# A change to a kernel

A Trainium2 kernel in Tile. Each change is traced through the code before it is run; then its result is given, and at the end why.

## The inputs

From the reference program:

~~~python
D_MODEL = 1024
BATCH = 1
SEQ = 1024
DEPTH = 1
HEAD_DIM = 64
ATTN_WIDTH = D_MODEL // 2
N_ATTN_HEADS = ATTN_WIDTH // HEAD_DIM
REC_WIDTH = D_MODEL - ATTN_WIDTH
REC_BLOCKS = 8
REC_BLOCK = REC_WIDTH // REC_BLOCKS
MIX_WIDTH = ATTN_WIDTH + REC_WIDTH
IN_WIDTH = 3 * ATTN_WIDTH + 2 * REC_WIDTH
REC_CONV = 4
LRU_C = 8.0
D_FF = 3 * D_MODEL
FFN_CONV = 3
WINDOW_DILATIONS = ((128, 1), (512, 4), (2048, 16))
BLOCK = 128
ROPE_THETA = 10000.0
EPS = 1e-6
NEG_INF = -1e30
kernel_name = "hybrid_dilated_attn_rglru_convffn"
_first_inputs = setup_inputs
_narrow_inputs = setup_inputs
~~~

The reference program's inputs, by name, type and shape:

~~~text
x: float32 [1, 1024, 1024]
positions: int32 [1, 1024]
g_mix: float32 [1, 1024]
w_in: float32 [1, 1024, 2560]
q_norm_g: float32 [1, 64]
k_norm_g: float32 [1, 64]
rec_conv_w: float32 [1, 4, 512]
rec_conv_b: float32 [1, 512]
w_rg: float32 [1, 8, 64, 64]
b_rg: float32 [1, 8, 64]
w_ig: float32 [1, 8, 64, 64]
b_ig: float32 [1, 8, 64]
lru_lambda: float32 [1, 512]
g_attn_out: float32 [1, 512]
g_rec_out: float32 [1, 512]
w_out: float32 [1, 1024, 1024]
g_ffn: float32 [1, 1024]
w_up: float32 [1, 1024, 6144]
ffn_conv_w: float32 [1, 3, 6144]
ffn_conv_b: float32 [1, 6144]
w_down: float32 [1, 3072, 1024]
~~~

## The kernel

This version passes the check below.

~~~python
from contextlib import ExitStack
import concourse.bass as bass
import concourse.tile as tile
from concourse import mybir
from concourse._compat import with_exitstack
F32 = mybir.dt.float32
F32R = mybir.dt.float32r
I32 = mybir.dt.int32
AF = mybir.ActivationFunctionType
OP = mybir.AluOpType
AX = mybir.AxisListType
PSUM = bass.MemoryType.PSUM
P = 128
S = 1024
D = 1024
NK = D // P
NT = S // P
H = 8
HD = 64
W = 512
DFF = 3072
NF = DFF // P
EPS = 1e-6
MAGIC = 12582912.0
INV2PI = 0.15915494309189535
PI2_1 = 6.28125
PI2_2 = 0.0019350051879882812
PI2_3 = 3.019916050561733e-07
PI = 3.1415925
E1 = 2.718281828459045
V_GMIX, V_GFFN, V_GATT, V_GREC = 0, 8, 16, 20
V_RCW, V_RCB, V_BRG, V_BIG, V_LAM = 24, 40, 44, 48, 52
V_FCW, V_FCB = 56, 200
NVEC = 248
NW2 = 9
NRAW = 3
C_MASK, C_MID, C_ID, C_ONE, C_SEL, C_BLK, C_FREQ = 0, 512, 640, 768, 896, 1024, 1028
NCST = 1060
@with_exitstack
def layer_kernel(ctx, tc, xT, xP, pos, vec, qkg, cst, w_in, w_rg, w_ig, w_out, w_up, w_down, out):
    nc = tc.nc
    V, A, G, T = nc.vector, nc.scalar, nc.gpsimd, nc.tensor
    def pool(name, side="left", space=bass.MemoryType.SB):
        st = ctx.enter_context(ExitStack())
        p = st.enter_context(tc.tile_pool(name=name, bufs=1, space=space, side=side, reuse_waits="tile"))
        return p, st
    cp, _ = pool("cp")
    sp, _ = pool("sp")
    pw, _ = pool("pw")
    py, _ = pool("py")
    dr = ctx.enter_context(tc.tile_pool(name="dr", bufs=1, space=bass.MemoryType.DRAM))
    pr, pr_close = pool("pr", "right")
    pa, pa_close = pool("pa", "right")
    pk, pk_close = pool("pk")
    ps, ps_close = pool("psA", space=PSUM)
    cur = [ps]
    nmm = [3]
    def big(p, tag, bufs, dt=F32):
        return p.tile([P, S], dt, name=tag, tag=tag, bufs=bufs)
    nw2 = [0]
    attn = [False]
    def w2():
        nw2[0] += 1
        second = nw2[0] % NW2 >= NW2 - 2 and not attn[0]
        t = pw.tile([P, 2, W], F32R, name="w2", tag="w2b" if second else "w2", bufs=2 if second else NW2 - 2)
        return t[:, 0, :], t[:, 1, :]
    def stg():
        return pw.tile([P, 2, W], F32R, name="stg", tag="stg", bufs=2)
    def mm(name="mm"):
        return cur[0].tile([P, S], F32, name=name, tag="mm", bufs=nmm[0])
    def sm(name="sm"):
        return cur[0].tile([P, W], F32, name=name, tag="sm", bufs=2)
    def cols(n, name, bufs=2):
        return sp.tile([P, n], F32, name=name, tag=name, bufs=bufs)
    def load_piece(src):
        raw = pw.tile([P, W], F32, name="raw", tag="raw", bufs=NRAW)
        nc.sync.dma_start(out=raw, in_=src)
        return raw
    def split_piece(raw, get=None):
        hi, lo = get or w2()
        A.activation(hi, raw, AF.Copy)
        V.tensor_tensor(lo, raw, hi.bitcast(F32), op=OP.subtract)
        return hi, lo
    def mm3(dst, wh, wl, xh, xl, first, last):
        T.matmul(dst, wh, xh, start=first, stop=False)
        T.matmul(dst, wh, xl, start=False, stop=False)
        T.matmul(dst, wl, xh, start=False, stop=last)
    CH = [slice(0, 512), slice(512, 1024)]
    def blocked(x):
        return x.rearrange("p (q r i) -> p q r i", r=4, i=32)
    def natural(x):
        return x.rearrange("p (q i r) -> p q r i", r=4, i=32)
    vecs = cp.tile([P, NVEC], F32, name="vecs")
    consts = cp.tile([P, NCST], F32, name="consts")
    qkgs = cp.tile([P, 2 * HD], F32, name="qkgs")
    posi = cp.tile([P, NT], I32, name="posi")
    mask = consts[:, C_MASK:C_MASK + 4 * P]
    mmid = consts[:, C_MID:C_MID + P]
    sel = consts[:, C_SEL:C_SEL + P]
    blk = consts[:, C_BLK:C_BLK + 4]
    ident = consts[:, C_ID:C_ID + P]
    ones = consts[:, C_ONE:C_ONE + P]
    freq = consts[:, C_FREQ:C_FREQ + 32]
    def vc(base, i):
        return vecs[:, base + i:base + i + 1]
    mh = cp.tile([P, 1], F32, name="mh")
    V.memset(mh, -0.5)
    warm = cp.tile([P, 1], F32, name="warm")
    A.activation(warm, mh, AF.Tanh)
    nc.sync.dma_start(out=vecs, in_=vec)
    def win_src(k, g):
        return w_in[k * P:(k + 1) * P, g * W:(g + 1) * W]
    xraw, wraw = [], []
    def load_x(k):
        x = big(pa, "xr", 4) if k < 4 else big(pr, "cv", 5)
        src = xP[k * P:(k + 1) * P, :]
        if k == 0:
            nc.sync.dma_start(out=x[:, CH[0]], in_=src[:, CH[0]])
            wraw.append(load_piece(win_src(k, 3)))
            nc.sync.dma_start(out=x[:, CH[1]], in_=src[:, CH[1]])
        else:
            nc.sync.dma_start(out=x, in_=src)
            wraw.append(load_piece(win_src(k, 3)))
        xraw.append(x)
    for k in range(4):
        load_x(k)
    nc.sync.dma_start(out=consts, in_=cst)
    nc.sync.dma_start(out=qkgs, in_=qkg)
    nc.sync.dma_start(out=posi, in_=pos)
    def rstd_cols(src, n, scale, name, bufs=2):
        ms = cols(n, name + "_m", bufs)
        V.tensor_scalar(ms, src, scale, EPS, op0=OP.mult, op1=OP.add)
        r = cols(n, name, bufs)
        G.tensor_tensor(r, ms, mh.to_broadcast([P, n]), op=OP.pow)
        return r
    def stat_cols(s2, p=None):
        p = sm("stat") if p is None else p
        for t in range(NT):
            T.matmul(p[:, t:t + 1], s2[:, t * P:(t + 1) * P], ones[:, 0:1], start=True, stop=True)
        return p
    def dg_tile():
        return cp.tile([P, W], F32, name="dg", tag="dg", bufs=2)
    def rows_of(r, dst, get=None):
        for c in range(2):
            dg = dg_tile()
            V.tensor_tensor(dg.rearrange("p (t j) -> p t j", j=P), ident.unsqueeze(1).to_broadcast([P, 4, P]),
                            r[:, c * 4:(c + 1) * 4].unsqueeze(2).to_broadcast([P, 4, P]), op=OP.mult)
            p = (get or sm)("rows")
            T.matmul(p, ones, dg, start=True, stop=True)
            A.activation(dst[:, CH[c]], p, AF.Copy)
    s2 = big(pa, "ga", 4)
    xh = [pk.tile([P, S], F32R, name=f"xh{k}") for k in range(NK)]
    xl = [pk.tile([P, S], F32R, name=f"xl{k}") for k in range(NK)]
    wxr, wgr = [], []
    xr01 = [mm("xr0"), mm("xr1")]
    for k in range(NK):
        x = xraw[k]
        cs = CH if k == 0 else [slice(0, S)]
        for i, c in enumerate(cs):
            A.activation(xh[k][:, c], x[:, c], AF.Copy, scale=vc(V_GMIX, k))
            if i == 0:
                wxr.append(split_piece(wraw[k]))
            V.scalar_tensor_tensor(xl[k][:, c], x[:, c], vc(V_GMIX, k), xh[k][:, c].bitcast(F32),
                                   op0=OP.mult, op1=OP.subtract)
        if k + 4 < NK:
            load_x(k + 4)
        for c in range(2):
            for f in range(2):
                mm3(xr01[f][:, CH[c]], wxr[k][0][:, f * P:(f + 1) * P], wxr[k][1][:, f * P:(f + 1) * P],
                    xh[k][:, CH[c]], xl[k][:, CH[c]], k == 0, k == NK - 1)
    for k in range(NK):
        if k == 0:
            A.activation(s2, xraw[k], AF.Square)
        else:
            sq = big(pa, "ga", 4)
            A.activation(sq, xraw[k], AF.Square)
            G.tensor_tensor(s2, s2, sq, op=OP.add)
    def proj_f(w, f, name):
        p = mm(name)
        for k in range(NK):
            for c in range(2):
                mm3(p[:, CH[c]], w[k][0][:, f * P:(f + 1) * P], w[k][1][:, f * P:(f + 1) * P],
                    xh[k][:, CH[c]], xl[k][:, CH[c]], k == 0, k == NK - 1)
        return p
    def rope_tables():
        n = NT * 32
        wk = big(pa, "ga", 4)
        ang, kf, r, c = (wk[:, i * n:(i + 1) * n] for i in range(4))
        posf = cols(NT, "posf", 1)
        V.tensor_copy(posf, posi)
        a3 = ang.rearrange("p (t j) -> p t j", j=32)
        V.tensor_tensor(a3, posf.unsqueeze(2).to_broadcast([P, NT, 32]),
                        freq.unsqueeze(1).to_broadcast([P, NT, 32]), op=OP.mult)
        V.tensor_scalar(kf, ang, INV2PI, MAGIC, op0=OP.mult, op1=OP.add)
        V.tensor_scalar(kf, kf, MAGIC, None, op0=OP.subtract)
        V.scalar_tensor_tensor(r, kf, -PI2_1, ang, op0=OP.mult, op1=OP.add)
        V.scalar_tensor_tensor(r, kf, -PI2_2, r, op0=OP.mult, op1=OP.add)
        V.scalar_tensor_tensor(r, kf, -PI2_3, r, op0=OP.mult, op1=OP.add)
        V.tensor_scalar(r, r, PI, -PI, op0=OP.min, op1=OP.max)
        V.scalar_tensor_tensor(c, r, -1.0, r, op0=OP.mult, op1=OP.max)
        V.tensor_scalar(c, c, -1.0, PI / 2, op0=OP.mult, op1=OP.add)
        A.activation(ang, r, AF.Sin)
        A.activation(kf, c, AF.Sin)
        sin3 = ang.rearrange("p (t j) -> p t j", j=32)
        cos3 = kf.rearrange("p (t j) -> p t j", j=32)
        gs = cols(4 * HD, "gs", 1)
        V.tensor_scalar(gs[:, 0:64], qkgs[:, 0:64], -0.125, None, op0=OP.mult)
        V.tensor_copy(gs[:, 64:128], qkgs[:, 64:128])
        V.tensor_scalar(gs[:, 128:256], gs[:, 0:128], -1.0, None, op0=OP.mult)
        tabs = []
        for i in range(2):
            t = big(pa, "ga", 4)
            ta = t[:, 0:512].rearrange("p (t j) -> p t j", j=HD)
            tb = t[:, 512:1024].rearrange("p (t j) -> p t j", j=HD)
            def gb(o):
                return gs[:, o:o + 32].unsqueeze(1).to_broadcast([P, NT, 32])
            V.tensor_tensor(ta[:, :, 0:32], cos3, gb(i * 64), op=OP.mult)
            V.tensor_tensor(ta[:, :, 32:64], cos3, gb(i * 64 + 32), op=OP.mult)
            V.tensor_tensor(tb[:, :, 0:32], sin3, gb(128 + i * 64 + 32), op=OP.mult)
            V.tensor_tensor(tb[:, :, 32:64], sin3, gb(i * 64), op=OP.mult)
            tabs.append((ta, tb))
        return tabs
    gws = []
    for i, wsrc in enumerate((w_rg, w_ig)):
        gw = pw.tile([P, 4, P], F32, name="raw", tag="raw", bufs=NRAW)
        V.memset(gw, 0.0)
        for par in range(2):
            nc.scalar.dma_start(out=gw[par * 64:(par + 1) * 64, :, par * 64:(par + 1) * 64],
                                in_=wsrc[par::2].rearrange("n c d -> c n d"))
        gh, gl_ = (x.rearrange("p (f c) -> p f c", c=P) for x in (lambda t: (t[:, 0, :], t[:, 1, :]))(stg()))
        A.activation(gh, gw, AF.Copy)
        V.tensor_tensor(gl_, gw, gh.bitcast(F32), op=OP.subtract)
        gws.append((gh, gl_))
    pstat = stat_cols(s2)
    rcol = rstd_cols(pstat[:, 0:NT], NT, 1.0 / D, "rcol", 1)
    xr_ps = [xr01[0], xr01[1], proj_f(wxr, 2, "xr2")]
    rB = big(pa, "ga", 4)
    rows_of(rcol, rB)
    lam = vecs[:, V_LAM:V_LAM + 4]
    spt = cols(4, "spt", 1)
    e1 = cols(4, "e1", 1)
    z = cols(4, "z", 1)
    z2 = cols(4, "z2", 1)
    base = cp.tile([P, 1], F32, name="base")
    V.memset(base, E1)
    V.scalar_tensor_tensor(z, lam, -1.0, lam, op0=OP.mult, op1=OP.min)
    G.tensor_tensor(e1, base.to_broadcast([P, 4]), z, op=OP.pow)
    V.tensor_scalar(z, e1, 2.0, None, op0=OP.add)
    V.reciprocal(z, z)
    V.tensor_tensor(z, z, e1, op=OP.mult)
    V.tensor_tensor(z2, z, z, op=OP.mult)
    V.tensor_scalar(spt, z2, 1.0 / 17, 1.0 / 15, op0=OP.mult, op1=OP.add)
    for q in (13, 11, 9, 7, 5, 3, 1):
        V.tensor_tensor(spt, spt, z2, op=OP.mult)
        V.tensor_scalar(spt, spt, 1.0 / q, None, op0=OP.add)
    V.tensor_tensor(spt, spt, z, op=OP.mult)
    V.tensor_scalar(z, lam, -1.0, 0.0, op0=OP.mult, op1=OP.max)
    V.scalar_tensor_tensor(spt, spt, 2.0, z, op0=OP.mult, op1=OP.add)
    V.tensor_scalar(spt, spt, 2.0, None, op0=OP.mult)
    hb = cols(8, "hb", 1)
    V.tensor_scalar(hb, vecs[:, V_BRG:V_BRG + 8], 0.5, None, op0=OP.mult)
    ns4 = cols(4, "ns4", 1)
    V.tensor_scalar(ns4, spt, -2.0, None, op0=OP.mult)
    xs = [None] * 4
    xc = [None] * 4
    gl = [None] * 4
    late = [None] * 4
    def rec_evac(f, p):
        xs[f] = big(pa, "xr", 4)
        if f == 0:
            y = big(pr, "cv", 5)
            A.activation(y, p, AF.Copy)
            p = y
        V.tensor_tensor(natural(xs[f]), blocked(p), blocked(rB), op=OP.mult)
    def rec_conv(f):
        x, y = xs[f], big(pr, "cv", 5)
        A.activation(y, x, AF.Identity, bias=vc(V_RCB, f), scale=vc(V_RCW, 3 * 4 + f))
        for j in (1, 2, 3):
            V.scalar_tensor_tensor(y[:, j:], x[:, 0:S - j], vc(V_RCW, (3 - j) * 4 + f), y[:, j:],
                                   op0=OP.mult, op1=OP.add)
        hi, lo = big(pr, "cv", 5, F32R), big(pr, "cv", 5, F32R)
        A.activation(hi, y, AF.Copy)
        V.tensor_tensor(lo, y, hi.bitcast(F32), op=OP.subtract)
        xc[f] = (y, hi, lo)
    def rec_gates(f):
        y, hi, lo = xc[f]
        th = []
        for i in range(2):
            p = mm("gate")
            for c in range(2):
                mm3(p[:, CH[c]], gws[i][0][:, f, :], gws[i][1][:, f, :], hi[:, CH[c]], lo[:, CH[c]], True, True)
            t = big(pr, "lt", 3)
            A.activation(t, p, AF.Tanh, bias=hb[:, i * 4 + f:i * 4 + f + 1], scale=0.5)
            th.append(t)
        t, ti = th
        e = big(pr, "lt", 3)
        A.activation(e, t, AF.Exp, bias=ns4[:, f:f + 1], scale=ns4[:, f:f + 1])
        A.activation(t, t, AF.Tanh, bias=spt[:, f:f + 1], scale=spt[:, f:f + 1])
        A.activation(e, e, AF.Copy, bias=0.5, scale=0.5)
        V.scalar_tensor_tensor(ti, ti, 1.0, y, op0=OP.add, op1=OP.mult)
        V.tensor_tensor(e, e, t, op=OP.mult)
        A.activation(t, e, AF.Copy, bias=1.0, scale=-2.0)
        V.scalar_tensor_tensor(e, e, 1.0, e, op0=OP.subtract, op1=OP.mult)
        late[f] = (t, ti, e)
    def rec_scan(f):
        t, ti, e = late[f]
        A.activation(e, e, AF.Sqrt, scale=-1.0)
        V.tensor_tensor(ti, ti, e, op=OP.mult)
        V.tensor_tensor_scan(e, t, ti, 0.0, op0=OP.mult, op1=OP.add)
        A.activation(gl[f], gl[f], AF.Gelu_apprx_tanh)
        G.tensor_tensor(gl[f], gl[f], e, op=OP.mult)
    def gr_evac(f, p):
        g = big(py, "gl", 4)
        V.tensor_tensor(natural(g), blocked(p), blocked(rB), op=OP.mult)
        gl[f] = g
    def rec_norm():
        s2r = big(pr, "cv", 5)
        A.activation(s2r, gl[0], AF.Square)
        for f in range(1, 4):
            sq = big(pr, "cv", 5)
            A.activation(sq, gl[f], AF.Square)
            G.tensor_tensor(s2r, s2r, sq, op=OP.add)
        pst = stat_cols(s2r)
        rr = rstd_cols(pst[:, 0:NT], NT, 1.0 / 512, "rrec", 1)
        rrB = big(pr, "cv", 5)
        rows_of(rr, rrB)
        for f in range(4):
            V.scalar_tensor_tensor(gl[f], gl[f], vc(V_GREC, f), rrB, op0=OP.mult, op1=OP.mult)
    def pieces(g):
        return [split_piece(load_piece(win_src(k, g))) for k in range(NK)]
    def proj_t(w, tp, name):
        p = mm(name)
        for k in range(NK):
            for j in range(2):
                ts = slice((2 * tp + j) * P, (2 * tp + j + 1) * P)
                o = p[:, CH[j]]
                T.matmul(o, xh[k][:, ts], w[k][0], start=k == 0, stop=False)
                T.matmul(o, xl[k][:, ts], w[k][0], start=False, stop=False)
                T.matmul(o, xh[k][:, ts], w[k][1], start=False, stop=k == NK - 1)
        return p
    def qk_norm_rope(p, tp, tab, last=False):
        y, sq = big(pa, "xr", 4), big(pa, "ga", 4)
        for j in range(2):
            A.activation(y[:, CH[j]], p[:, CH[j]], AF.Copy, scale=rcol[:, 2 * tp + j:2 * tp + j + 1])
        A.activation(sq, y, AF.Square)
        y3 = y.rearrange("p (h d) -> p h d", d=HD)
        ss = cols(16, "ss")
        V.tensor_reduce(out=ss, in_=sq.rearrange("p (h d) -> p h d", d=HD), axis=AX.X, op=OP.add)
        r = rstd_cols(ss, 16, 1.0 / HD, "qkr")
        V.tensor_tensor(y3, y3, r.unsqueeze(2).to_broadcast([P, 16, HD]), op=OP.mult)
        ta, tb = tab
        for j in range(2):
            t = 2 * tp + j
            yj = y3[:, j * H:(j + 1) * H, :]
            sj = sq.rearrange("p (h d) -> p h d", d=HD)[:, j * H:(j + 1) * H, :]
            for a, b in ((0, 32), (32, 0)):
                V.tensor_tensor(sj[:, :, a:a + 32], yj[:, :, b:b + 32],
                                tb[:, t:t + 1, a:a + 32].to_broadcast([P, H, 32]), op=OP.mult)
            V.tensor_tensor(yj, yj, ta[:, t:t + 1, :].to_broadcast([P, H, HD]), op=OP.mult)
        (V if last else G).tensor_tensor(y, y, sq, op=OP.add)
        return y
    stores = {n: [dr.tile([P, 2, S], F32R, name=f"{n}{f}") for f in range(4)] for n in "kq"}
    def to_feature(ys, half, name):
        for f in range(4):
            p = sm("tr")
            for j in range(4):
                T.transpose(p[:, j * P:(j + 1) * P], ys[j // 2][:, (j % 2) * W + f * P:(j % 2) * W + (f + 1) * P], ident)
            st = stg()
            A.activation(st[:, 0, :], p, AF.Copy)
            V.tensor_tensor(st[:, 1, :], p, st[:, 0, :].bitcast(F32), op=OP.subtract)
            nc.gpsimd.dma_start(out=stores[name][f][:, :, CH[half]], in_=st)
    vs = []
    def v_evac(p, t):
        v = big(pr, "cv" if t < 5 else "lt", 5 if t < 5 else 3, F32R).rearrange("p (h d) -> p h d", d=P)
        r = rcol[:, t:t + 1]
        pv_ = p.rearrange("p (h d) -> p h d", d=HD)
        A.activation(v[:, :, 0:HD], pv_, AF.Copy, scale=r)
        V.scalar_tensor_tensor(v[:, :, HD:P], pv_, r, v[:, :, 0:HD].bitcast(F32), op0=OP.mult, op1=OP.subtract)
        vs.append(v)
    wgr = pieces(4)
    for f in range(3):
        rec_evac(f, xr_ps[f])
    rec_conv(0)
    rec_evac(3, proj_f(wxr, 3, "xr3"))
    gr_evac(0, proj_f(wgr, 0, "gr"))
    rec_conv(1)
    rec_gates(0)
    tabs = rope_tables()
    gr_evac(1, proj_f(wgr, 1, "gr"))
    rec_scan(0)
    rec_conv(2)
    gr_evac(2, proj_f(wgr, 2, "gr"))
    rec_gates(1)
    rec_scan(1)
    rec_conv(3)
    wk = pieces(1)
    gr_evac(3, proj_f(wgr, 3, "gr"))
    rec_gates(2)
    rec_scan(2)
    ys = [qk_norm_rope(proj_t(wk, 0, "k"), 0, tabs[1])]
    rec_gates(3)
    rec_scan(3)
    ys.append(qk_norm_rope(proj_t(wk, 1, "k"), 1, tabs[1]))
    p = proj_t(wk, 2, "k")
    rec_norm()
    to_feature(ys, 0, "k")
    ys = [qk_norm_rope(p, 2, tabs[1])]
    wq = pieces(0)
    ys.append(qk_norm_rope(proj_t(wk, 3, "k"), 3, tabs[1]))
    p = proj_t(wq, 0, "q")
    to_feature(ys, 1, "k")
    ys = [qk_norm_rope(p, 0, tabs[0])]
    ys.append(qk_norm_rope(proj_t(wq, 1, "q"), 1, tabs[0]))
    p = proj_t(wq, 2, "q")
    to_feature(ys, 0, "q")
    ys = [qk_norm_rope(p, 2, tabs[0])]
    wv = pieces(2)
    ys.append(qk_norm_rope(proj_t(wq, 3, "q"), 3, tabs[0], True))
    p = proj_t(wv, 0, "v")
    for t in range(2):
        v_evac(p[:, CH[t]], t)
    to_feature(ys, 1, "q")
    p = proj_t(wv, 1, "v")
    for t in range(2):
        v_evac(p[:, CH[t]], 2 + t)
    ps_close.close()
    pa_close.close()
    attn[0] = True
    pq, pq_close = pool("pq", "right")
    pb, psb_close = pool("psB", space=PSUM)
    def split_big(src, hi, lo, g=None, eng=None):
        if g is None:
            A.activation(hi, src, AF.Copy)
            (eng or V).tensor_tensor(lo, src, hi.bitcast(F32), op=OP.subtract)
        else:
            A.activation(hi, src, AF.Copy, scale=g)
            V.scalar_tensor_tensor(lo, src, g, hi.bitcast(F32), op0=OP.mult, op1=OP.subtract)
    mixr = []
    x2d = [dr.tile([P, S], F32, name=f"x2d{d}") for d in range(8)]
    def wo_load(d, c):
        return split_piece(load_piece(w_out[d, :, c * W:(c + 1) * W]))
    def wo_mm(p, c, w, mix):
        for f in range(4):
            q = slice(f * P, (f + 1) * P)
            mm3(p, w[0][:, q], w[1][:, q], mix[f][0][:, CH[c]], mix[f][1][:, CH[c]], f == 0, f == 3)
    fill = {}
    def wo_tile():
        return pb.tile([P, W], F32, name="wo", tag="wo", bufs=1)
    def filler(n):
        d, c = divmod(n, 2)
        if c == 0:
            x = big(py, "gl", 4)
            nc.sync.dma_start(out=x, in_=xT[d * P:(d + 1) * P, :])
            fill[d] = (x, split_piece(load_piece(w_out[d, :, W:2 * W])))
        x, w = fill[d]
        p = wo_tile()
        wo_mm(p, c, w, mixr)
        V.tensor_tensor(x[:, CH[c]], x[:, CH[c]], p, op=OP.add)
        if c == 1:
            nc.sync.dma_start(out=x2d[d], in_=x)
    def stacks(h):
        f, r = h // 2, slice((h % 2) * 64, (h % 2 + 1) * 64)
        qs, kd, kl = (big(pb_ if h % 2 else pq, "so" if h % 2 else "se", 3, F32R) for _ in range(3))
        nc.gpsimd.dma_start(out=qs[0:64, :], in_=stores["q"][f][r, 0, :])
        nc.gpsimd.dma_start(out=kd[0:64, :], in_=stores["k"][f][r, 0, :])
        nc.gpsimd.dma_start(out=kd[64:128, :], in_=stores["k"][f][r, 0, :])
        nc.gpsimd.dma_start(out=qs[64:128, :], in_=stores["q"][f][r, 1, :])
        nc.gpsimd.dma_start(out=kl[0:64, :], in_=stores["k"][f][r, 1, :])
        return qs, kd, kl
    def tp_tile():
        return pb.tile([P, W], F32, name="t", tag="t", bufs=3)
    def swap_in(src):
        x = cols(16, "sx", 3)
        V.tensor_tensor(x.rearrange("p (c b) -> p c b", b=4), src.unsqueeze(2).to_broadcast([P, 4, 4]),
                        blk.unsqueeze(1).to_broadcast([P, 4, 4]), op=OP.mult)
        return x
    def swap_mm(x):
        p = tp_tile()
        T.matmul(p[:, 0:16], sel, x, start=True, stop=True)
        return p
    def swap_out(p):
        y = cols(16, "sy", 3)
        V.tensor_tensor(y.rearrange("p (c b) -> p c b", b=4), p[:, 0:16].rearrange("p (c b) -> p c b", b=4),
                        blk.unsqueeze(2).to_broadcast([P, 4, 4]), op=OP.mult)
        d = cols(4, "sd", 6)
        V.tensor_reduce(out=d, in_=y.rearrange("p (c b) -> p b c", b=4), axis=AX.X, op=OP.add)
        return d
    K0 = [0, 0, 0, 0, 3, 4, 4, 4]
    UNITS = [None, (0, 1), (2,), (3,), (4, 5), (6,), (7,)]
    GROUPS = [[(q, 0) for q in range(4)], [(q, 1) for q in range(1, 4)], [(2, 2), (3, 2), (3, 3), (4, 3)],
              [(q, 4) for q in range(4, 8)], [(q, 5) for q in range(5, 8)], [(6, 6), (7, 6), (7, 7)],
              [(None, r) for r in range(4)]]
    sts, hd, ls, af, s2a, mixa = {}, {}, [None] * 4, [None] * 4, [], []
    def head_start(h):
        if h % 2 == 0:
            ls[h // 2] = cols(16, "l")
        qm = pw.tile([P, W], F32R, name="qm", tag="raw", bufs=NRAW)
        (A.copy if h < 3 else G.tensor_copy)(qm.rearrange("p (r q i) -> p q r i", r=4, i=32), blocked(sts[h][0][:, CH[1]]))
        hd[h] = {"loc": {}, "nm": cols(8, "nm", 3), "nmm": cols(4, "nmm", 3), "lm": cols(4, "lm", 3), "qm": qm}
    def score(h, u):
        d = hd[h]
        qs, kd, kl = sts[h]
        p = pb.tile([P, W], F32, name="s", tag="s", bufs=2)
        if u == 0:
            for r in range(4):
                c = slice(r * P, (r + 1) * P)
                q = d["qm"][:, c]
                T.matmul(p[:, c], q, blocked(kd[:, CH[0]])[:, :, r, :], start=True, stop=False)
                T.matmul(p[:, c], q[0:64], blocked(kl[0:64, CH[0]])[:, :, r, :], start=False, stop=True)
        else:
            c0 = 0
            for qb in UNITS[u]:
                q, k = slice(qb * P, (qb + 1) * P), slice(K0[qb] * P, (qb + 1) * P)
                n = k.stop - k.start
                T.matmul(p[:, c0:c0 + n], qs[:, q], kd[:, k], start=True, stop=False)
                T.matmul(p[:, c0:c0 + n], qs[0:64, q], kl[0:64, k], start=False, stop=True)
                c0 += n
        d["s", u] = p
    def mask_min(h, u):
        d = hd[h]
        p = d.pop(("s", u))
        x = pq.tile([P, W], F32, name="p", tag="pmid" if u == 0 else "p", bufs=2 if u == 0 else 6)
        if u == 0:
            d["pm"] = x
            for r in range(4):
                c = slice(r * P, (r + 1) * P)
                V.tensor_tensor_reduce(out=x[:, c], in0=p[:, c], in1=mmid, scale=1.0, scalar=3e38,
                                       op0=OP.add, op1=OP.min, accum_out=d["nmm"][:, r:r + 1])
            return
        c0 = 0
        for qb in UNITS[u]:
            n = (qb + 1 - K0[qb]) * P
            V.tensor_tensor_reduce(out=x[:, c0:c0 + n], in0=p[:, c0:c0 + n], in1=mask[:, 4 * P - n:4 * P], scale=1.0,
                                   scalar=3e38, op0=OP.add, op1=OP.min, accum_out=d["nm"][:, qb:qb + 1])
            d["loc"][qb] = (x, c0, n)
            c0 += n
    def all_min(h, u):
        if u >= 4:
            d = hd[h]
            q0, q1 = UNITS[u][0], UNITS[u][-1] + 1
            V.tensor_tensor(d["nm"][:, q0:q1], d["nm"][:, q0:q1], d["nmb"][:, q0 - 4:q1 - 4], op=OP.min)
    def row_exp(h, u):
        d = hd[h]
        for qb in UNITS[u]:
            x, c0, n = d["loc"][qb]
            i = qb * 2 + h % 2
            A.activation(x[:, c0:c0 + n], x[:, c0:c0 + n], AF.Exp, bias=d["nm"][:, qb:qb + 1], scale=-1.0,
                         accum_out=ls[h // 2][:, i:i + 1])
    def mid_exp(h, r):
        d = hd[h]
        c = slice(r * P, (r + 1) * P)
        A.activation(d["pm"][:, c], d["pm"][:, c], AF.Exp, bias=d["nmc"][:, r:r + 1], scale=-1.0,
                     accum_out=d["lm"][:, r:r + 1])
    def turn(h, g):
        d = hd[h]
        p = tp_tile()
        for n, (q, k) in enumerate(GROUPS[g]):
            x, c0 = (d["pm"], k * P) if q is None else (d["loc"][q][0], d["loc"][q][1] + (k - K0[q]) * P)
            T.transpose(p[:, n * P:(n + 1) * P], x[:, c0:c0 + P], ident)
        d["t", g] = p
    def p_hi(h, g):
        d, n = hd[h], len(GROUPS[g]) * P
        d["x", g] = w2()
        A.activation(d["x", g][0][:, 0:n], d["t", g][:, 0:n], AF.Copy)
    def p_lo(h, g):
        d, n = hd[h], len(GROUPS[g]) * P
        hi, lo = d["x", g]
        V.tensor_tensor(lo[:, 0:n], d.pop(("t", g))[:, 0:n], hi[:, 0:n].bitcast(F32), op=OP.subtract)
    def p_v(h, g):
        d = hd[h]
        def pv(k, g, a, n, c0, first=False, last=False):
            for m in range(2):
                T.matmul(d["o"][:, c0:c0 + n], vs[k][:, h, :], d["x", g][m][:, a:a + n],
                         start=first and m == 0, stop=last and m == 1)
        if g in (0, 3):
            d["o"] = pb.tile([P, W], F32, name="o", tag="o", bufs=2)
        if g == 0:
            pv(0, 0, 0, 512, 0, first=True)
        elif g == 1:
            pv(1, 1, 0, 384, 128)
        elif g == 2:
            pv(2, 2, 0, 256, 256)
            pv(3, 2, 256, 128, 384, last=True)
        elif g == 3:
            pv(4, 3, 0, 512, 0, first=True)
            pv(3, 2, 384, 128, 0)
        elif g == 4:
            pv(5, 4, 0, 384, 128)
        elif g == 5:
            pv(6, 5, 0, 256, 256)
            pv(7, 5, 256, 128, 384)
        else:
            for r in range(4):
                for m in range(2):
                    T.matmul(blocked(d["o"])[:, :, r, :], yv[r][:, h, :], d["x", 6][m][:, r * P:(r + 1) * P],
                             start=False, stop=r == 3 and m == 1)
    def out_copy(h):
        t = pw.tile([P, W], F32, name="ot", tag="raw", bufs=NRAW)
        A.activation(t[0:64, :], hd[h]["o"][64:128, :], AF.Copy)
        hd[h]["ot"] = (hd[h]["o"], t)
    def out_add(h, c):
        f, i = h // 2, h % 2
        o, t = hd[h].pop("ot")
        if i == 0 and c == 0:
            af[f] = big(pb_, "af", 4)
        V.tensor_tensor(natural(af[f][i * 64:(i + 1) * 64, CH[c]]), blocked(o[0:64, :]), blocked(t[0:64, :]), op=OP.add)
    def swap_l(h):
        lb = swap_out(hd[h]["x3"])
        l4 = ls[h // 2].rearrange("p (q i) -> p i q", i=2)[:, h % 2, 4:8]
        V.tensor_tensor(l4, l4, lb, op=OP.add)
    lbs = {}
    def inv_l(f):
        rl = cols(16, "rl")
        V.reciprocal(rl, ls[f])
        for c in range(2):
            lbs[c] = dg_tile()
            V.tensor_copy(lbs[c].rearrange("p (a d) -> p a d", d=HD), rl[:, c * 8:(c + 1) * 8].unsqueeze(2).to_broadcast([P, 8, HD]))
    def inv_turn(c):
        p = tp_tile()
        for j in range(4):
            T.transpose(p[:, j * P:(j + 1) * P], lbs[c][:, j * P:(j + 1) * P], ident)
        lbs[c] = p
    def inv_mul(f, c):
        a = natural(af[f][:, CH[c]])
        V.tensor_tensor(a, a, blocked(lbs.pop(c)), op=OP.mult)
    def inv_sq(f, c):
        if f == 0:
            if c == 0:
                s2a.append(big(pb_, "s2a", 1))
            A.activation(s2a[0][:, CH[c]], af[f][:, CH[c]], AF.Square)
        else:
            sq = dg_tile()
            A.activation(sq, af[f][:, CH[c]], AF.Square)
            G.tensor_tensor(s2a[0][:, CH[c]], s2a[0][:, CH[c]], sq, op=OP.add)
    def mix_r(f):
        mixr.append((big(pb_, "mr", 8, F32R), big(pb_, "mr", 8, F32R)))
        A.activation(mixr[f][0], gl[f], AF.Copy)
    def mix_r_lo(f):
        (V if f < 2 else G).tensor_tensor(mixr[f][1], gl[f], mixr[f][0].bitcast(F32), op=OP.subtract)
    def mix_a(f):
        n = 2 * f
        t = [big(pr, "cv" if n + m < 5 else "lt", 5 if n + m < 5 else 3, F32R) for m in range(2)]
        mixa.append(t)
        split_big(af[f], *t, g=vc(V_GATT, f))
    fl = {}
    def fill_load(d):
        x = big(py, "gl", 4)
        nc.sync.dma_start(out=x, in_=xT[d * P:(d + 1) * P, :])
        fl[d] = [x, load_piece(w_out[d, :, W:2 * W])]
    def fill_split(d):
        t = pq.tile([P, 2, W], F32R, name="wf", tag="wf", bufs=1)
        fl[d][1] = split_piece(fl[d][1], (t[:, 0, :], t[:, 1, :]))
    def fill_mm(n, part):
        d, c = divmod(n, 2)
        if part == 0:
            fl["p", n] = wo_tile()
        wh, wl = fl[d][1]
        for i in range(4 * part, 4 * part + 4):
            f, m = divmod(i, 3)
            w, x = ((wh, 0), (wh, 1), (wl, 0))[m]
            T.matmul(fl["p", n], w[:, f * P:(f + 1) * P], mixr[f][x][:, CH[c]], start=i == 0, stop=i == 11)
    def fill_add(n):
        d, c = divmod(n, 2)
        x = fl[d][0]
        V.tensor_tensor(x[:, CH[c]], x[:, CH[c]], fl["p", n], op=OP.add)
        if c == 1:
            nc.sync.dma_start(out=x2d[d], in_=x)
    fo = {}
    def first_load(d):
        fo[d] = [load_piece(w_out[d, :, 0:W]), None, None]
    def first_split(d):
        fo[d][0] = split_piece(fo[d][0])
    def first_mm(d, fs):
        w = fo[d][0]
        for c in range(2):
            if fo[d][1 + c] is None:
                fo[d][1 + c] = pb.tile([P, W], F32, name="wa", tag="os"[d == 0], bufs=2)
            for f in fs:
                q = slice(f * P, (f + 1) * P)
                mm3(fo[d][1 + c], w[0][:, q], w[1][:, q], mixa[f][0][:, CH[c]], mixa[f][1][:, CH[c]], f == 0, f == 3)
    def v_stream():
        ps4 = [tp_tile(), wo_tile()] + [pb.tile([P, W], F32, name="o", tag="o", bufs=2) for _ in range(2)]
        for k in range(NK):
            for j in range(4):
                ts = slice((4 + j) * P, (5 + j) * P)
                for n, (x, w) in enumerate(((xh[k], wv[k][0]), (xl[k], wv[k][0]), (xh[k], wv[k][1]))):
                    T.matmul(ps4[j], x[:, ts], w, start=k == 0 and n == 0, stop=k == NK - 1 and n == 2)
                    yield
        for j in range(4):
            v_evac(ps4[j], 4 + j)
    def run(gen, n):
        for _ in range(n):
            if next(gen, 0) == 0:
                break
    yv = []
    def y_load(r):
        y = stg() if r < 2 else pw.tile([P, 2, W], F32R, name="yv", tag="w2b", bufs=2)
        y = y.rearrange("p a w -> p (a w)")
        for k in range(4):
            nc.gpsimd.dma_start(out=y[32 * k:32 * (k + 1), :], in_=vs[k][32 * r:32 * (r + 1)].rearrange("p h d -> p (h d)"))
        yv.append(y.rearrange("p (h d) -> p h d", d=P))
    NS, V0, VN = 7, 40, 8
    ENG = {mybir.EngineType.PE, mybir.EngineType.DVE, mybir.EngineType.Activation, mybir.EngineType.Pool}
    with tc.manual_schedule(engines=ENG):
        sts[0] = stacks(0)
        vgen = v_stream()
        run(vgen, V0)
        head_start(0)
        for step in range(-NS, H * NS):
            R, t = divmod(step, NS)
            n = R + 1
            back, front, rest = 0 <= R < H, n < H, 0 < R <= H
            nxt = divmod(step + 1, NS)
            d = hd.get(R)
            if step == -4:
                y_load(0)
                y_load(1)
            if step == 0:
                sts[1] = stacks(1)
                head_start(1)
                sts[2] = stacks(2)
                y_load(2)
                y_load(3)
            if t == 1 and 0 < R and R + 2 < H:
                sts[R + 2] = stacks(R + 2)
            if t == 4 and 0 <= R and R + 2 < H:
                head_start(R + 2)
            if back and t == 2:
                fill_load(R)
            if R == H - 1 and t in (3, 5):
                first_load(t // 2 - 1)
            if R == H - 1 and t == 6:
                first_split(0)
            if back and t == 4:
                out_copy(R)
            if rest and t == 1:
                out_copy(R - 1)
            if back:
                p_hi(R, t)
            if front and 3 <= t <= 6:
                row_exp(n, t - 2)
            if back and t in (0, 1):
                row_exp(R, t + 5)
            if back and t in (3, 4):
                mid_exp(R, 2 * t - 6)
                mid_exp(R, 2 * t - 5)
            if 1 <= R < H and t == 4:
                fill_add(2 * R - 2)
            if 1 < R <= H and t == 0:
                fill_add(2 * R - 3)
            hu = (R, 6) if t == 0 else (n, t - 1)
            if 0 <= hu[0] < H:
                mask_min(*hu)
                all_min(*hu)
            if back and t == 2:
                d["nmc"] = swap_out(d["x2"])
            if front and t == 3:
                hd[n]["nmb"] = swap_out(hd[n]["x1"])
            if rest and t == 0:
                swap_l(R - 1)
            if back and t == 0:
                d["x2"] = swap_in(d["nm"][:, 4:8])
            if front and t == 1:
                hd[n]["x1"] = swap_in(hd[n]["nmm"])
            if back and t == 5:
                d["x3"] = swap_in(d["lm"])
            if back:
                p_lo(R, t)
            if back and t == 5:
                out_add(R, 0)
            if rest and t == 2:
                out_add(R - 1, 1)
            if back and t == 6:
                fill_split(R)
            if rest and R % 2 == 0:
                f = R // 2 - 1
                if t == 3:
                    inv_l(f)
                if t in (5, 6):
                    inv_mul(f, t - 5)
                    inv_sq(f, t - 5)
            if R == 0 and 2 <= t < 6:
                mix_r(t - 2)
            if R == 0 and 3 <= t < 7:
                mix_r_lo(t - 3)
            if R == H - 1 and t in (3, 5, 6):
                mix_a({3: 0, 5: 1, 6: 2}[t])
            if front:
                score(n, t)
            if step < 0:
                run(vgen, VN)
                if t == NS - 1:
                    run(vgen, 1000)
                    pk_close.close()
                    pb_, pb_close = pool("pb")
            if 1 <= R < H and t in (2, 3, 5, 6):
                fill_mm(2 * (R - 1) + (t - 1) // 3, (t - 1) % 3)
            if back and t == 1:
                d["x2"] = swap_mm(d["x2"])
            if front and t == 2:
                hd[n]["x1"] = swap_mm(hd[n]["x1"])
            if back and t == 6:
                d["x3"] = swap_mm(d["x3"])
            if rest and R % 2 == 0 and t in (4, 5):
                inv_turn(t - 4)
            if back and t > 0:
                p_v(R, t - 1)
            if rest and t == 0:
                p_v(R - 1, 6)
            if 1 <= R < H and t in (1, 4):
                fill_mm(2 * (R - 1) + (t - 1) // 3, 0)
            if 0 <= nxt[0] < H:
                turn(*nxt)
        R = H - 1
        fill_add(13)
        swap_l(R)
        inv_l(3)
        p_v(R, 6)
        for j in range(3):
            fill_mm(14, j)
        inv_turn(0)
        inv_turn(1)
        out_copy(R)
        out_add(R, 1)
        inv_mul(3, 0)
        inv_mul(3, 1)
        first_split(1)
        first_mm(0, range(3))
        sq = [dg_tile() for _ in range(2)]
        for c in range(2):
            A.activation(sq[c], af[3][:, CH[c]], AF.Square)
            V.tensor_tensor(s2a[0][:, CH[c]], s2a[0][:, CH[c]], sq[c], op=OP.add)
        pstat = stat_cols(s2a[0], tp_tile())
        fill_add(14)
        ra = rstd_cols(pstat[:, 0:NT], NT, 1.0 / 512, "ra", 1)
        mix_a(3)
        for j in range(3):
            fill_mm(15, j)
        first_mm(1, range(3))
        raB = big(py, "gl", 4)
        rows_of(ra, raB, lambda n: tp_tile())
        fill_add(15)
        first_mm(0, (3,))
        first_mm(1, (3,))
    attn[0] = False
    pb_close.close()
    pq_close.close()
    px, _ = pool("px")
    x2, h2 = [], []
    s2f = big(py, "gl", 4)
    def wo_attn(d, p, w, fs):
        for f in fs:
            q = slice(f * P, (f + 1) * P)
            for c in range(2):
                mm3(p[:, CH[c]], w[0][:, q], w[1][:, q], mixa[f][0][:, CH[c]], mixa[f][1][:, CH[c]], f == 0, f == 3)
    def wo_out(d, ps2):
        x = px.tile([P, S], F32, name=f"x2{d}")
        nc.sync.dma_start(out=x, in_=x2d[d])
        m = big(py, "gl", 4)
        for p, c in ps2:
            V.tensor_tensor(m[:, c], p, raB[:, c], op=OP.mult)
        V.tensor_tensor(x, x, m, op=OP.add)
        x2.append(x)
        hi, lo = (px.tile([P, S], F32R, name=f"h{n}{d}") for n in "hl")
        split_big(x, hi, lo, vc(V_GFFN, d))
        h2.append((hi, lo))
        if d == 0:
            A.activation(s2f, x, AF.Square)
        else:
            A.activation(m, x, AF.Square)
            G.tensor_tensor(s2f, s2f, m, op=OP.add)
    for d in range(2):
        wo_out(d, zip(fo[d][1:], CH))
    psb_close.close()
    ps, ps_close = pool("psC", space=PSUM)
    cur[0] = ps
    for d in range(2, 8):
        w = wo_load(d, 0)
        p = mm("wo")
        wo_attn(d, p, w, range(4))
        wo_out(d, [(p, slice(0, S))])
    pr_close.close()
    pm, pm_close = pool("pm", "right")
    def g4(name, dt=F32):
        return big(pm, "ma", 8, dt)
    def up_load(ft):
        return [split_piece(load_piece(w_up[ft, :, c * W:(c + 1) * W])) for c in range(2)]
    def up_mm(wu):
        p = mm("up")
        for k in range(NK):
            wh, wl = wu[k // 4]
            q = (k % 4) * P
            for c in range(2):
                mm3(p[:, CH[c]], wh[:, q:q + P], wl[:, q:q + P], h2[k][0][:, CH[c]], h2[k][1][:, CH[c]],
                    k == 0, k == NK - 1)
        return p
    def ffn_conv(p, ft):
        u, y = big(py, "gl", 4), g4("y")
        V.tensor_tensor(u, p, rfB, op=OP.mult)
        A.activation(y, u, AF.Identity, bias=vc(V_FCB, ft), scale=vc(V_FCW, 2 * 48 + ft))
        for j in (1, 2):
            V.scalar_tensor_tensor(y[:, j:], u[:, 0:S - j], vc(V_FCW, (2 - j) * 48 + ft), y[:, j:],
                                   op0=OP.mult, op1=OP.add)
        return y
    GRP = 2
    gbuf = {}
    def up_gate(ft):
        yg = ffn_conv(up_mm(up_load(ft)) if ft else up0, ft)
        A.activation(yg, yg, AF.Gelu_apprx_tanh)
        return yg
    def up_up(ft, yg):
        yu = ffn_conv(up_mm(up_load(NF + ft)), NF + ft)
        V.tensor_tensor(yg, yg, yu, op=OP.mult)
        hi, lo = g4("gh", F32R), g4("glo", F32R)
        split_big(yg, hi, lo)
        gbuf[ft] = (hi, lo)
    def down(g):
        fts = range(g * GRP, (g + 1) * GRP)
        wd = {ft: [split_piece(load_piece(w_down[ft * P:(ft + 1) * P, c * W:(c + 1) * W])) for c in range(2)] for ft in fts}
        final = g == NF // GRP - 1
        def part(d, p, fs):
            for ft in fs:
                wh, wl = wd[ft][d // 4]
                q = (d % 4) * P
                gh, glo = gbuf[ft]
                for c in range(2):
                    mm3(p[:, CH[c]], wh[:, q:q + P], wl[:, q:q + P], gh[:, CH[c]], glo[:, CH[c]],
                        ft == fts[0], ft == fts[-1])
        early = {}
        if final:
            for d in range(3):
                early[d] = mm("dn")
                part(d, early[d], fts[:1])
        for d in range(8):
            if d in early:
                p = early[d]
                part(d, p, fts[1:])
            else:
                p = mm("dn")
                part(d, p, fts)
            for c in (CH if final else [slice(0, S)]):
                V.tensor_tensor(x2[d][:, c], x2[d][:, c], p[:, c], op=OP.add)
                if final:
                    nc.sync.dma_start(out=out[d * P:(d + 1) * P, c], in_=x2[d][:, c])
    up0 = up_mm(up_load(0))
    pf = stat_cols(s2f)
    rf = rstd_cols(pf[:, 0:NT], NT, 1.0 / D, "rf", 1)
    rfB = big(py, "gl", 4)
    rows_of(rf, rfB)
    for ft in range(NF):
        yg = up_gate(ft)
        if ft == 1:
            ps_close.close()
            cur[0], _ = pool("psD", space=PSUM)
            nmm[0] = 4
        if ft % GRP == 0 and ft:
            down(ft // GRP - 1)
        up_up(ft, yg)
    down(NF // GRP - 1)
def _consts():
    import numpy as np
    c = np.zeros((P, NCST), np.float32)
    s = np.arange(S)
    tok = s // P * P + s % 32 * 4 + s % P // 32
    def logc(delta):
        cnt = ((delta >= 0) & (delta <= 128)).astype(np.int64)
        cnt += (delta >= 0) & (delta <= 512) & (delta % 4 == 0)
        cnt += (delta >= 0) & (delta <= 2048) & (delta % 16 == 0)
        return np.where(cnt > 0, -np.log(np.maximum(cnt, 1)), 1e30)
    c[:, C_MASK:C_MASK + 4 * P] = logc(tok[384:512, None] - tok[None, 0:512])
    g = np.arange(P)
    mid = logc(512 + 4 * (g[:, None] - g[None, :]))
    mid[0:32, 96:128] = 1e30
    c[:, C_MID:C_MID + P] = mid
    c[:, C_SEL:C_SEL + P] = g[:, None] % 32 == g[None, :] % 32
    c[:, C_BLK:C_BLK + 4] = g[:, None] // 32 == np.arange(4)[None, :]
    c[:, C_ID:C_ID + P] = np.eye(P)
    c[:, C_ONE:C_ONE + P] = 1.0
    c[:, C_FREQ:C_FREQ + 32] = (np.float32(10000.0) ** (-np.arange(32, dtype=np.float32) / np.float32(32)))[None, :]
    return c
def kernel(**inputs):
    import numpy as np
    import concourse.bacc as bacc
    from concourse.bass_utils import run_bass_kernel_spmd
    a = {k: np.asarray(v) for k, v in inputs.items()}
    def col(v):
        v = v.reshape(-1, P)
        return np.ascontiguousarray(v.T)
    vec = np.concatenate([
        col(a["g_mix"][0]), col(a["g_ffn"][0]), col(a["g_attn_out"][0]), col(a["g_rec_out"][0]),
        col(a["rec_conv_w"][0]), col(a["rec_conv_b"][0]), col(a["b_rg"][0]), col(a["b_ig"][0]),
        col(a["lru_lambda"][0]), col(a["ffn_conv_w"][0]), col(a["ffn_conv_b"][0])], axis=1)
    qkg = np.broadcast_to(np.concatenate([a["q_norm_g"][0], a["k_norm_g"][0]])[None, :], (P, 2 * HD))
    ins = {
        "xT": a["x"][0].T,
        "xP": a["x"][0].T.reshape(D, NT, 32, 4).transpose(0, 1, 3, 2).reshape(D, S),
        "pos": a["positions"][0].reshape(NT, 32, 4).transpose(0, 2, 1).reshape(NT, P).T,
        "vec": vec,
        "qkg": qkg,
        "cst": _consts(),
        "w_in": a["w_in"][0],
        "w_rg": a["w_rg"][0],
        "w_ig": a["w_ig"][0],
        "w_out": a["w_out"][0].reshape(8, P, 8, P).transpose(2, 1, 0, 3).reshape(8, P, 1024),
        "w_up": a["w_up"][0].reshape(8, P, 48, P).transpose(2, 1, 0, 3).reshape(48, P, 1024),
        "w_down": a["w_down"][0],
    }
    ins = {k: np.ascontiguousarray(v) for k, v in ins.items()}
    nc = bacc.Bacc("TRN2", target_bir_lowering=False, num_devices=1)
    arrays, args = {}, []
    for k, v in ins.items():
        arrays[f"in_{k}_dram"] = v
        args.append(nc.dram_tensor(f"in_{k}_dram", v.shape, mybir.dt.from_np(v.dtype), kind="ExternalInput").ap())
    args.append(nc.dram_tensor("out_0_dram", (D, S), F32, kind="ExternalOutput").ap())
    with tile.TileContext(nc, schedule_with_timeline_sim=True) as tc:
        layer_kernel(tc, *args)
    r = run_bass_kernel_spmd(nc, [arrays], core_ids=[0])
    return np.ascontiguousarray(r.results[0]["out_0_dram"].T)[None]
~~~

## The check

Each version is built for the chip and then run in the instruction-level simulator with its race detector on. The run must end, and the outputs must be finite and agree with the reference within bounds. A version can fail by a data race, a semaphore race, a deadlock, NaN or inf, wrong values, a read of memory that it has not written, or a refusal by the build. The simulator fills memory that was never written with NaN and refuses most reads of bytes that still belong to an earlier tile. Tile gives a tile its slot at its first write; tiles of one tag take their slots in the order in which the code first writes them, while other ready work may be reordered; a deadlock over slots is found when the kernel is built. The race detector takes semaphore waits and drains, with what follows from them, as order. Queue order serves between TensorE's matmuls and transposes, except in the row-tile case below; on another engine it does not order a compute instruction's write after an earlier compute instruction's read, whatever the distance. It also counts as data races, when nothing orders them, two engines on one PSUM bank and 32-partition quadrant, reads included; two matmuls from different row tiles of one tiling mode into one bank and quadrant; and two Pool instructions in which different Q7 cores both read or both write the same 16 partitions, the cores being counted from each operand's start partition. A wait on an engine's compute instruction covers its earlier compute instructions. Most reads of SBUF or PSUM bytes last written under another tensor's name are refused, padding included.

## Change 1, to the kernel above

~~~diff
--- before.py
+++ after.py
@@ -360,12 +360,12 @@
         (V if last else G).tensor_tensor(y, y, sq, op=OP.add)
         return y
     stores = {n: [dr.tile([P, 2, S], F32R, name=f"{n}{f}") for f in range(4)] for n in "kq"}
-    def to_feature(ys, half, name):
+    def to_feature(ys, half, name, get=None):
         for f in range(4):
             p = sm("tr")
             for j in range(4):
                 T.transpose(p[:, j * P:(j + 1) * P], ys[j // 2][:, (j % 2) * W + f * P:(j % 2) * W + (f + 1) * P], ident)
-            st = stg()
+            st = (get or stg)()
             A.activation(st[:, 0, :], p, AF.Copy)
             V.tensor_tensor(st[:, 1, :], p, st[:, 0, :].bitcast(F32), op=OP.subtract)
             nc.gpsimd.dma_start(out=stores[name][f][:, :, CH[half]], in_=st)
@@ -419,7 +419,7 @@
     p = proj_t(wv, 0, "v")
     for t in range(2):
         v_evac(p[:, CH[t]], t)
-    to_feature(ys, 1, "q")
+    to_feature(ys, 1, "q", lambda: big(pa, "ga", 4, F32R).rearrange("p (a w) -> p a w", a=2))
     p = proj_t(wv, 1, "v")
     for t in range(2):
         v_evac(p[:, CH[t]], 2 + t)
~~~

### Trace

1. Hunk 1: `to_feature` gains `get=None`, and `st = (get or stg)()` replaces `st = stg()`. Hunk 2: the call `to_feature(ys, 1, "q", ...)` passes a lambda that takes `big(pa, "ga", 4, F32R)` and views it as `p (a w) -> p a w` with a=2. Touched: tag "ga" in `pa` (4 slots of 4096 bytes), tag "stg" in `pw` (2 slots), and later the bytes of `pa` reused by `pq`. No PSUM bank or hand-written semaphore is altered.

2. Shapes and call form. `big` gives [128, 1024] F32R and the view is [128, 2, 512], which is the shape of `stg()`. `get` is called with no argument and the lambda takes none. `st[:, 0, :]` covers elements 0..511 and `st[:, 1, :]` covers 512..1023. The bitcast on a slice of a view has the same form as `gh.bitcast(F32)` on the rearranged gate pieces. The DMA target `stores["q"][f][:, :, 512:1024]` is [128, 2, 512], and both sides are F32R on gpsimd. The other three `to_feature` calls leave `get` as None and keep `stg`.

3. Space. F32R and F32 are both 4 bytes, so the "ga" slot stays 4096 bytes and `bufs` stays 4. Growth is 0 bytes.

4. Are the bytes written before they are read? For each f, ACT writes half 0 from `p`; VectorE reads it and `p` and writes half 1; the DMA then reads 1024 elements per partition. Both halves are fully covered under the new tile's name. ACT and VectorE may both read PSUM, and their outputs are in SBUF, so engine access is legal.

5. Can "ga" run out of slots and close a cycle? First writes in code order near the end: `wk`, then the two `t` of `rope_tables`, then one `sq` for each of eight `qk_norm_rope` calls, then the four new tiles. `rB` was written earlier and its last reader is `gr_evac(3, ...)`. `tabs[1]` ends with the fourth k call, and `tabs[0]` with the fourth q call. So before f=0 the possibly live tiles are `tabs[0]` and the q `sq` tiles of tp=2 and tp=3. The transposes for f=0 at j=2,3 read `ys[1]`, which is ready only after `tensor_tensor(y, y, sq)` of tp=3; j=0,1 need the tp=2 add. All older "ga" users are therefore finished before the first new tile can be written. f=0,1,2,3 take four slots, and none waits for another's DMA. No cycle appears.

6. Same-slot ordering. If f=0 lands on the slot of `tabs[0]`, is VectorE's write of half 1 ordered after VectorE's old reads? Queue order would not serve. ACT's first write waits for the old tile's readers, and VectorE's subtract waits for ACT's result, so the order follows through semaphores. On the slot of the tp=2 `sq`, the last reader is a Pool add; ACT waits for it in the same way.

7. Closing `pa`. The call stands before `pa_close.close()`, so the pool is open. `pq` then takes the right-hand space: "se" 3 × 4096, "pmid" 2 × 2048, "p" 6 × 2048, "wf" 4096, a total of 32768 bytes against `pa`'s 8 × 4096 = 32768. The last reader of some of those bytes is now an outgoing DMA. Could `stacks(0)` or an early `mask_min` overwrite bytes that DMA still reads? The Trainium skill's DMA page says that two DMAs on one queue are not ordered and that the full completion semaphore is needed. The pool carries `reuse_waits="tile"`, and each old tile's release depends on all accessors, the DMA included. Tile's wait therefore falls on the DMA's completion.

8. Can those waits close a loop inside `manual_schedule`? The four store DMAs are written before the block and need only work also written before it. `stacks(0)` comes later on Pool and already needs `stores["q"][0]` complete before reading it. The first "p" tiles on VectorE wait for DMAs whose producers precede them. The dependence runs forward only.

9. The freed "stg" tag. The q half-1 call no longer takes four "stg" turns, so `y_load(0)` and `y_load(1)` follow tiles from q half 0. Their release DMAs are earlier, and the order of first writes in the tag stays consistent.

10. Forecast. No wrong operand, missing write or slot cycle was found, and the arithmetic is unchanged. The riskiest new access is the `pq` write over a `pa` "ga" tile still being read by a store DMA; a release on all accessors closes it. A pass is expected.

Verdict before the run: it passes the check (chance of passing: 92 in 100).

### Result

The version passed the check.

## Why change 1 passed

A near version deadlocked:

~~~text
DeadlockException: Deadlock detected!
Tile gl_2189 (needed by I-2190, InstDMACopy from kernel.py::650) is waiting for a slot of tag 'gl' (without tag= or offset=, a tile's tag is its name) of pool 'py' (bufs=4); all of that tag's slots are held by gl_592, gl_706, gl_771, gl_902.
Tile w2_1815 (needed by I-1816, InstActivation from kernel.py::371) is waiting for a slot of tag 'w2b' of pool 'pw' (bufs=2); all of that tag's slots are held by w2_1636, w2_1641.
If the tiles on a line above must be live at the same time, raise bufs= for their tag or give some of them another tag.
  line 1017, in kernel: with tile.TileContext(nc, schedule_with_timeline_sim=True) as tc:
~~~

From that version to this one:

~~~diff
--- before.py
+++ after.py
@@ -60,10 +60,8 @@
     nw2 = [0]
     attn = [False]
-    def w2t():
+    def w2():
         nw2[0] += 1
         second = nw2[0] % NW2 >= NW2 - 2 and not attn[0]
-        return pw.tile([P, 2, W], F32R, name="w2", tag="w2b" if second else "w2", bufs=2 if second else NW2 - 2)
-    def w2():
-        t = w2t()
+        t = pw.tile([P, 2, W], F32R, name="w2", tag="w2b" if second else "w2", bufs=2 if second else NW2 - 2)
         return t[:, 0, :], t[:, 1, :]
     def stg():
@@ -422,5 +420,5 @@
     for t in range(2):
         v_evac(p[:, CH[t]], t)
-    to_feature(ys, 1, "q", w2t)
+    to_feature(ys, 1, "q", lambda: big(pa, "ga", 4, F32R).rearrange("p (a w) -> p a w", a=2))
     p = proj_t(wv, 1, "v")
     for t in range(2):
~~~

The easy break is the slot supply behind `st = (get or stg)()`. The tiles are needed after `wv = pieces(2)`, whose eight pairs stay live until `v_stream`. This version takes `big(pa, "ga", 4, F32R)`. Its older users (`tabs[0]`, the `sq` tiles) end with the tp=3 add, which f=0's transposes already need, so four slots serve four tiles. `pa_close.close()` comes later.

The near version passed `w2t`. Counting `nw2`: `wxr` takes 1-8, `pieces(4)` 9-16, `pieces(1)` 17-24, `pieces(0)` 25-32, `wv` 33-40. With `nw2[0] % NW2 >= NW2 - 2`, numbers 34 and 35 (`wv[1]`, `wv[2]`) hold both `w2b` slots. The four new tiles are 41-44; 41 and 42 go to `w2`, where `wv` holds six of seven, and 43 (f=2) asks for `w2b`. That matches `w2_1815`, needed by an activation, with `w2_1636` and `w2_1641` likely `wv[1]` and `wv[2]`. Their last readers are `v_stream` matmuls, written later and using `psB` tiles that likely wait for psA's "tr" tiles. The `gl` line likely follows: `fill_load(0)` waits on `gl` tiles that `mix_r` and `mix_r_lo` have yet to read. Rule, from the message and the check: a tile's first write waits until a slot of its tag is free.

On a chip. No chip run of this version is shown, and a pass in the simulator leaves that open.

The trace in hindsight. The forecast was right. Step 5 decided it: it listed the live "ga" tiles and tied their last readers to the `ys[1]` that f=0's transposes need. Recounted: "ga" 4 × 4096 bytes, with the new tile also 4096; `pq` is 12288 + 4096 + 12288 + 4096 = 32768, equal to `pa`'s eight slots; the eight `sq` tiles and three other `to_feature` calls hold. The pass settles, in the simulator, the doubts of steps 6 and 7 about overwriting a slot or `pq` bytes that a store DMA still reads; the DMA completion wait there rests on Tile's releases, not on a semaphore written in the kernel.

To carry over. When a staging tile is moved to another tag, list which tiles hold that tag's slots at its first write, and check that their last readers come before it rather than in work that waits for it.
